# A change to a kernel

A Trainium2 kernel in Tile. Each change is traced through the code before it is run; then its result is given, and at the end why.

## The inputs

From the reference program:

~~~python
D_MODEL = 2048
BATCH = 1
SEQ = 256
DEPTH = 1
SGU_WIDTH = D_MODEL // 2
SGU_CHUNK = 128
SGU_GROUPS = 8
SGU_GROUP_DIM = SGU_WIDTH // SGU_GROUPS
HY_WIDTH = D_MODEL // 2
HY_ORDER = 2
HY_SHORT = 3
HY_EMB = 33
HY_BANDS = (HY_EMB - 1) // 2
HY_FILTER_HIDDEN = 64
HY_DIRS = 2
HY_DECAY_TARGET = 1e-2
HY_FAST_DECAY = 0.3
HY_SLOW_DECAY = 1.5
HY_FILTER_INIT_SCALE = 0.05
N_BRANCHES = 2
D_FF = 4 * D_MODEL
IN_WIDTH = 2 * SGU_WIDTH + (HY_ORDER + 1) * HY_WIDTH + N_BRANCHES * D_MODEL
N_MOD = 6
DEEPNORM_ALPHA = (2.0 * DEPTH) ** 0.25
DEEPNORM_BETA = (8.0 * DEPTH) ** -0.25
LN_EPS = 1e-5
DEPTH_2 = 2
PLE_DIM = 256
POOL_EXPAND = 2
E_POOL = POOL_EXPAND * D_MODEL
POOL_WINDOWS = (2, 4, 8, 16)
N_POOL_GROUPS = len(POOL_WINDOWS)
G_POOL = E_POOL // N_POOL_GROUPS
N_HEADS = D_MODEL // 128
Q_RANK = 512
KV_RANK = 512
NOPE_DIM = 128
ROPE_DIM = 64
V_DIM = 128
QK_DIM = NOPE_DIM + ROPE_DIM
E_MLA = N_HEADS * V_DIM
ROPE_THETA = 10000.0
Q_BLOCK = 128
NEG_INF = -1e30
def setup_inputs(seed=0):
    out = dict(first_inputs(seed))
    for name, value in second_inputs(seed + 1).items():
        if name != "x":
            out[name + "_2"] = value
    return out
def setup_inputs(seed=0):
    import zlib
    import numpy as np
    out = dict(_drawn_inputs(seed))
    spreads = {}
    factors = {'b_ada': 4.589,
     'b_in': 8.0,
     'sgu_ln_g': 8.0,
     'sgu_ln_b': 8.0,
     'sgu_b': 8.0,
     'hy_conv_b': 8.0,
     'hy_w1': 5.372,
     'hy_b1': 8.0,
     'hy_w2': 4.528,
     'hy_b2': 8.0,
     'hy_freq': 8.0,
     'hy_w3': 4.513,
     'b_o': 4.278,
     'b_m1': 8.0,
     'b_m2': 3.976,
     'post_norm_2': 2.74,
     'pool_scale_2': 3.306,
     'mla_q_norm_2': 5.577,
     'mla_kv_norm_2': 3.804,
     'ple_norm_2': 23.172}
    for name, (base, spread) in spreads.items():
        noise = np.random.default_rng([zlib.crc32(name.encode()), seed]).standard_normal(out[name].shape)
        drawn = base * np.exp(spread * noise) if base else spread * noise
        out[name] = __import__('jax').numpy.asarray(drawn.astype(out[name].dtype))
    for name, factor in factors.items():
        out[name] = (out[name] * factor).astype(out[name].dtype)
    return out
~~~

## The kernel

This version passes the check below. Parts that the changes do not touch are left out, as marked.

~~~python
import math
from collections import deque
from contextlib import ExitStack
import numpy as np
import concourse.bass as bass
import concourse.tile as tile
from concourse import mybir
from concourse._compat import with_exitstack
F32 = mybir.dt.float32
F32R = mybir.dt.float32r
I32 = mybir.dt.int32
AF = mybir.ActivationFunctionType
ALU = mybir.AluOpType
MUL, ADD, SUB = ALU.mult, ALU.add, ALU.subtract
P = 128
T = 256
D = 2048
# ... lines 18 to 43 left out
    def __init__(self, hi, lo, w=T):
        self.hi, self.lo, self.w = hi, lo, w
    def h(self, kt):
        return self.hi[kt // 8][:, kt % 8, :]
    def l(self, kt):
        return self.lo[kt // 8][:, kt % 8, :]
# ... lines 50 to 54 left out
def kernel_body(ctx: ExitStack, tc: tile.TileContext, A, dbg=None, stop=None):
    nc = tc.nc
    act, vec, pool, pe = nc.scalar, nc.vector, nc.gpsimd, nc.tensor
    cp = ctx.enter_context(tc.tile_pool(name="cp", bufs=1))
    wraw = ctx.enter_context(tc.tile_pool(name="wraw", bufs=3))
    wsp = ctx.enter_context(tc.tile_pool(name="wsp", bufs=3))
    bigp = ctx.enter_context(tc.tile_pool(name="bigp", bufs=13))
# ... lines 62 to 67 left out
    def nm(s):
        uid[0] += 1
        return f"{s}_{uid[0]}"
    def big(shape, dt=F32, n="b"):
        return bigp.tile(shape, dt, name=nm(n), tag="big")
    def m2(shape, dt=F32, n="m2"):
        return m2p.tile(shape, dt, name=nm(n), tag="m2")
    def m1(shape=(P, T), dt=F32, n="m1"):
        return m1p.tile(list(shape), dt, name=nm(n), tag="m1")
    def mmps(n="mm"):
        return psum.tile([P, 2, T], F32, name=nm(n), tag="mm")
    def axps(shape=(P, 2, T), n="ax"):
        return psum.tile(list(shape), F32, name=nm(n), tag="ax")
    def big16(dt, n):
        return [big([P, 8, T], dt, n), big([P, 8, T], dt, n)]
    def newact(n, kts=16, w=T):
        if kts == 16:
            return Act([big([P, 8, w], F32R, n + "h") for _ in range(2)],
                       [big([P, 8, w], F32R, n + "l") for _ in range(2)], w)
        return Act([big([P, 8, T], F32R, n + "h")], [big([P, 8, T], F32R, n + "l")])
    def rank_one(a, i, c_):
        for t in range(2):
            src = c_[:, 8 * t:8 * t + 8]
            act.activation(a.hi[t][:, :, T + i], src, AF.Copy)
            vec.tensor_sub(a.lo[t][:, :, T + i], src, a.hi[t][:, :, T + i])
    def tiny(n):
        return tinyp.tile([P, 4], F32, name=nm(n), tag="tiny")
    def k16(t, kt):
        return t[kt // 8][:, kt % 8, :]
    def bcast(ap1d, n):
        return bass.AP(tensor=ap1d.tensor, offset=ap1d.offset, ap=[[0, P], [1, n]])
    def dump(name, ap):
        if dbg and name in dbg:
            nc.gpsimd.dma_start(dbg[name], ap)
    def dump16(name, t):
        if dbg and name in dbg:
# ... lines 104 to 112 stand in the diff
        return V[:, VOFF[name] + i:VOFF[name] + i + n]
    ones = cp.tile([P, P], F32, name="ones")
    vec.memset(ones, 1.0)
# ... lines 116 to 119 left out
    epsrms = cp.tile([P, 1], F32, name="epsrms")
    vec.memset(epsrms, RMS_EPS)
    halfpi = cp.tile([P, 1], F32, name="halfpi")
# ... lines 123 to 128 stand in the diff
        pe.matmul(ps, ones[0:1, :], crow[:, 512 * i:512 * i + 512], start=True, stop=True)
        act.activation(cond[:, 512 * i:512 * i + 512], ps, AF.Silu)
    items = []
    def w_items(name, idxs=None, cols_=2048):
        ap = A[name]
        for i in (range(ap.shape[0]) if idxs is None else idxs):
            items.append(("w", ap[i], cols_))
    modA = cp.tile([P, 16, 2], F32, name="modA")
# ... lines 137 to 162 stand in the diff
                credit -= 1
    items = head + merged
    nb_ = 0
    for q in range(4):
# ... lines 167 to 171 left out
        for j in range(16):
            items.append(("w", A["w_m2"][16 * q + j], 2048))
            if q == 0 and j == 8:
# ... lines 175 to 188 stand in the diff
    for g in range(4):
        w_items("w_uq", [g])
        w_items("w_uqpe", [g], 1024)
        w_items("w_uk", [g])
        w_items("w_uv", [g])
        w_items("w_min", range(9 + 4 * g, 13 + 4 * g))
# ... lines 195 to 201 stand in the diff
            self.sp = 0
            self.raw = {}
# ... lines 204 to 228 stand in the diff
        def pump_one(self):
            if self.sp < len(items) and len(self.ready) < S:
                self.process()
        def pump(self):
            while self.sp < len(items) and len(self.ready) < S:
                self.process()
        def get(self):
            while not self.ready:
                self.process()
            return self.ready.popleft()
    ws = Stream()
    bgq = deque()
    def bg():
        while bgq:
            try:
                next(bgq[0])
                return
            except StopIteration:
                bgq.popleft()
    def drain():
        while bgq:
            bg()
    def mm3(ps, w1, w2, a, kt, start, stop_):
        pe.matmul(ps, w1, a.h(kt), start=start, stop=False)
        pe.matmul(ps, w1, a.l(kt), start=False, stop=False)
        pe.matmul(ps, w2, a.h(kt), start=False, stop=stop_)
# ... lines 255 to 257 left out
    def post(fn, n=0):
        later.append([n, fn])
    def run_later(everything=False):
# ... lines 261 to 267 left out
    def end_job(last=False, nstep=1, pump=True):
        if last:
            run_later(True)
        for _ in range(nstep):
            bg()
        if pump:
            ws.pump()
        run_later()
    def job(a, nkt, evac, k0=0, nstep=1, nb=None, last=False, hook=None, pump=True):
        hi, lo = ws.get()
        nb = nb or 16 // nkt
        for pr in range(max(1, nb // 2)):
# ... lines 280 to 285 left out
            if hook and pr == hook[0]:
                hook[1]()
# ... lines 288 to 297 stand in the diff
                    kt == 0, kt == 15)
        def evac(self, evacs):
            for e, ps in zip(evacs, self.ps):
                e(0, flat(ps)[:, 0:self.a.w])
            end_job()
    def jobs_k(a, evacs, mid=None):
        kj = KJobs(a, len(evacs))
        for kt in range(16):
# ... lines 306 to 308 left out
        kj.evac(evacs)
    def pipe(n, stages):
        for i in range(n + len(stages) - 1):
# ... lines 312 to 329 stand in the diff
    act.dma_start(skips, A["hy_skip"])
    FT = big([P, 4, 2, T], F32, "FT")
    act.dma_start(FT[:, 2:4], A["dft"][:, 2:4])
    Cu, NSu = FT[:, 2], FT[:, 3]
# ... lines 334 to 340 stand in the diff
            ps = axps((P, 512), "dl")
            pe.matmul(ps, ones[0:1, :], drow[:, 512 * i:512 * i + 512], start=True, stop=True)
            for tt in range(2):
# ... lines 344 to 346 left out
        vec.tensor_scalar(k, a, INV_2PI, MAGIC, op0=MUL, op1=ADD)
        vec.tensor_scalar(k, k, MAGIC, None, op0=SUB)
        for c_ in (C1, C2, C3):
# ... lines 350 to 352 left out
    def kgen():
        prev = fe
        for l in range(2):
            ps = axps((P, 512), "mlp")
            rows = 64 if l == 0 else P
# ... lines 358 to 360 left out
            reduce_2pi(a, [rows, T])
            h_ = m1([rows, T], F32, "mlph")
            act.activation(h_, a, AF.Sin)
# ... lines 364 to 378 stand in the diff
                pool.tensor_add(kc[:, tt, :], hw[:, 0, :], hw[:, 1, :])
                pool.tensor_sub(kd[:, tt, :], hw[:, 0, :], hw[:, 1, :])
            pool.tensor_add(kc[0:1, 0, :], kc[0:1, 0, :], skips[0:1, i, :])
            kcd[i] = (kc, kd)
        def spectra(i):
            kps[i] = []
            for M, s_ in zip((Cu, NSu), kcd.pop(i)):
                ps = axps(n="kps")
# ... lines 387 to 391 left out
        def keep(i):
            q, o = divmod(i, 2)
            if o == 0:
# ... lines 395 to 444 stand in the diff
        dst = cv[c][:, b, :]
        def e(_, ps):
            zt = m1(n="zt")
            act.activation(zt, ps, AF.Identity, bias=col("b_h", i))
            def f():
                act.activation(dst, zt, AF.Identity, bias=col("cb", i), scale=col("cw1", i))
                vec.scalar_tensor_tensor(dst[:, 1:], zt[:, :T - 1], col("cw0", i), dst[:, 1:], op0=MUL, op1=ADD)
                z2 = m1(n="z2")
                act.activation(z2, zt, AF.Identity, scale=col("cw2", i))
                pool.tensor_add(dst[:, :T - 1], dst[:, :T - 1], z2[:, 1:])
            post(f)
        return e
    def hyena(q, cv):
        src = cv[0]
        for o in range(2):
# ... lines 460 to 484 left out
            Y = big([P, 2, 2, 2, T], F32R, "Y")
# ... lines 486 to 501 left out
            if o == 1:
                dump(f"hy_{q}", y)
                act.activation(YB.hi[0][:, 2 * q:2 * q + 2, :], y, AF.Copy)
# ... lines 505 to 530 stand in the diff
        for kg_ in range(4):
            hi, lo = ws.get()
            for kl in range(4):
# ... lines 534 to 540 left out
            if kg_ == 3:
                for tt in range(2):
                    d = vn[:, tt, nh * 512:nh * 512 + 512]
# ... lines 544 to 550 stand in the diff
            mv = m1([P, 3], F32, "mv")
            for i in range(2):
                vec.bn_stats(st[:, i, :], vn[:, tt, i * 512:i * 512 + 512])
            vec.bn_aggr(mv[:, 0:2], st)
            act.activation(mv[:, 2:3], mv[:, 1:2], AF.Sqrt, bias=epsln)
            vec.reciprocal(mv[:, 2:3], mv[:, 2:3])
            vec.tensor_scalar(vn[:, tt, :], vn[:, tt, :], mv[:, 0:1], mv[:, 2:3], op0=SUB, op1=MUL)
# ... lines 558 to 566 stand in the diff
        for g in range(8):
            ps = axps(n="sg")
# ... lines 569 to 574 left out
            split(SG[0], g, t)
            if g in (1, 3, 5, 6):
                yield
# ... lines 578 to 597 stand in the diff
            for kt in range(8):
# ... lines 599 to 610 stand in the diff
        def __init__(self, mean):
            self.mean = mean
            self.s1 = m1(n="S1") if mean else None
            self.s2 = m1(n="S2")
            self.first = True
        def add(self, d, last=False):
# ... lines 617 to 627 left out
        def rstd(self, n, eps):
            ps = axps(n="st")
# ... lines 630 to 644 left out
    class LNorm:
        def __init__(self, dt_, a, g, extra=None):
            self.d, self.a, self.g, self.extra = dt_, a, g, extra
            self.st = Stats(True)
# ... lines 649 to 661 left out
            def f():
                scaled_split(self.a, j, d, self.g[:, j:j + 1])
                self.st.add(d, j == 15)
                if self.extra:
                    self.extra(j, d)
            post(f)
        def finish(self):
            self.mu, self.r = self.st.rstd(D, epsln)
            self.mr = m1(n="mr")
            vec.tensor_mul(self.mr, self.mu, self.r)
# ... lines 672 to 678 stand in the diff
    B2 = cp.tile([P, 16], F32, name="B2")
# ... lines 680 to 689 stand in the diff
            x_ = k16(rt, j)
            act.activation(x_, x_, AF.Identity, bias=gbo[:, j:j + 1], scale=ALPHA)
# ... lines 692 to 697 stand in the diff
    accb = cp.tile([P, 16], F32, name="accb")
    pool.tensor_scalar(acca, cols("ln1_g", 0, 16), ALPHA, None, op0=MUL)
    pool.tensor_scalar(accb, cols("ln1_b", 0, 16), ALPHA, None, op0=MUL)
# ... lines 701 to 705 left out
    XG = None
    for q in range(4):
# ... lines 708 to 753 left out
                pool.tensor_add(modB[:, 48:64], modB[:, 48:64], cols("b_ada_b", 48, 16))
# ... lines 755 to 760 left out
        if q == 3:
# ... lines 762 to 767 left out
            XG = newact("xg", w=T + 2)
# ... lines 769 to 795 left out
    hres = facc
# ... lines 797 to 801 left out
        for o, s_ in ((pa[:, 0, :], ln2.st.s1), (pa[:, 1, :], ln2.st.s2), (pb[:, 0, :], s3),
                      (pb[:, 1, :], s45[:, 0, :]), (pc[:, 0, :], s45[:, 1, :])):
# ... lines 804 to 808 left out
        act.activation(rs2, rs2, AF.Sqrt, bias=epsln)
        act.activation(mr1, mu2, AF.Identity, scale=gs[:, 1:2])
# ... lines 811 to 818 left out
        act.activation(rr, rr, AF.Sqrt, bias=gs[:, 2:3])
# ... lines 820 to 823 left out
    for i in range(4):
        kj = KJobs(XG, 1)
# ... lines 826 to 834 stand in the diff
        pool.tensor_mul(d, d, rs2)
        act.activation(d, d, AF.Identity, bias=col("ln2_b", j), scale=col("ln2_g", j))
# ... lines 837 to 841 left out
        act.activation(b, mr1, AF.Identity, scale=pc[:, 0:1])
        vec.scalar_tensor_tensor(b, rr, pc[:, 1:2], b, op0=MUL, op1=SUB)
        pool.tensor_add(out, out, b)
    def warm(f):
        t = tiny("warm")
        act.activation(t[:, 0:1], epsrms, f)
    def load_p(l):
        pt = big([P, 2, T], F32, "pt")
        pool.dma_start(pt, A["p"][l])
        ph, pl = big([P, 2, T], F32R, "ph"), big([P, 2, T], F32R, "pl")
        act.activation(ph, pt, AF.Copy)
        vec.tensor_sub(pl, pt, ph)
        return Act([ph], [pl])
# ... lines 855 to 857 left out
    for s_ in pads:
        for t in s_:
            pool.memset(t[:, 0:16], 0.0)
    oacc = None
    PLs = {}
    def u_jobs(g):
        wn = WINDOWS[g]
        PL = PLs[g] = newact("pl", 8)
        def ue(j):
            def e(_, ps):
# ... lines 868 to 876 left out
                def f():
                    t = m1(n="pl")
                    vec.scalar_tensor_tensor(t, src[:, 16:], 1.0 / wn, u[:, 16:], op0=MUL, op1=SUB)
                    split(PL, j, t)
                post(f, 1 if g > 1 else 0)
            return e
        j0 = 0
# ... lines 884 to 921 stand in the diff
                t = m1(n="sgz")
                ln_evac(ps, t)
                def f():
                    act.activation(sg[:, j, :], t, AF.Silu)
                    if g < 2:
# ... lines 927 to 933 stand in the diff
                    j = 2 * c_ + b
# ... lines 935 to 941 stand in the diff
            def e(pr, ps):
                i = 8 * c_ + 2 * pr
# ... lines 944 to 979 stand in the diff
        def ge(j):
            def e(_, ps):
                t = m1(n="gt")
                vec.tensor_mul(t, ps, r2)
# ... lines 984 to 991 stand in the diff
                        scaled_split(XN, j, h_, col("pre1", j))
                        st3.add(h_)
                    else:
                        nc.sync.dma_start(A["out"][:, j, :], h_)
# ... lines 996 to 1002 stand in the diff
        end_job()
        for j in range(4, 16):
            job(XP, 16, ge(j), last=j == 15)
        return XN, st3
    XN, st = ple(0, st, oacc, True, PA)
# ... lines 1008 to 1025 left out
    rin = [None]
    kraw = m1(n="kraw")
    LT = newact("lat", 8)
# ... lines 1029 to 1036 stand in the diff
            t = m1(n="lt")
            vec.tensor_mul(t, ps, rin[0])
            def f():
                scaled_split(LT, i, t, col("qn" if s_ else "kvn", i % 4))
                if i % 4 == 0:
                    stq[s_] = Stats(False)
                stq[s_].add(t)
# ... lines 1044 to 1075 left out
        job(XN, 16, lat_e(i), last=i == 7)
# ... lines 1077 to 1127 left out
        for s_ in range(6):
# ... lines 1129 to 1135 left out
    OG = Act([], [])
    def og_half(i):
        OG.hi.append(big([P, 8, T], F32R, "ogh"))
        OG.lo.append(big([P, 8, T], F32R, "ogl"))
    def og_split(j):
        def s0(k):
# ... lines 1142 to 1148 stand in the diff
        def qe(pr, ps):
            vec.tensor_mul(qk[:, 0, 2 * pr:2 * pr + 2, :], ps, two(rq[0]))
        def pqe(pr, ps):
# ... lines 1152 to 1158 left out
        job(LT, 4, qe, k0=4, hook=(0, get_rq) if gi == 0 else None)
        job(LT, 4, pqe, k0=4, nb=2)
        job(LT, 4, ke)
        hi, lo = ws.get()
        vt = [m2([P, 512], F32, "vt") for _ in range(2)]
        pst = [mmps("v") for _ in range(2)]
        for tt in range(2):
# ... lines 1166 to 1176 left out
        for j in range(4):
            if j == 1:
                drain()
                bgq.append(attn(gi, qk, pq, vt))
            def e(_, ps, j=j):
                t = m1(n="gz")
                vec.tensor_mul(t, ps, rin[0])
# ... lines 1184 to 1206 stand in the diff
    return v.T
def _pack_a(w):
    k, n = w.shape
# ... lines 1210 to 1217 left out
def _consts():
# ... lines 1219 to 1224 left out
    dft = np.ascontiguousarray(m.reshape(4, 2, P, T).transpose(2, 0, 1, 3))
# ... lines 1226 to 1229 left out
    feats = np.concatenate([tl[None], np.cos(ang), -np.sin(ang)]).astype(np.float32)
    lo_, hi_ = math.log(1e-2) / 1.5, math.log(1e-2) / 0.3
    deltas = np.abs(np.linspace(lo_, hi_, 1024, dtype=np.float32))
# ... lines 1233 to 1242 left out
    return dict(dft=dft, feats=feats, deltas=deltas[None, :], negt=-tl, invc=invc, mask=mask, sel=sel,
                ident=np.eye(P, dtype=np.float32), invf=invf)
def _layout(i):
    f = {k: np.asarray(v) for k, v in i.items()}
    c = _consts()
    w_in, b_in = f["w_in"][0], f["b_in"][0]
    out = {}
    out["x"] = np.ascontiguousarray(f["x"][0].T.reshape(16, P, T).transpose(1, 0, 2))
# ... lines 1251 to 1256 stand in the diff
    out["w_gb"] = _pack_a(w_in[:, 7168:])
    ab = np.stack([f["w_branch_a"][0], f["w_branch_b"][0]]).reshape(2, 8, P, 16, P)
# ... lines 1259 to 1313 left out
    A = {n: nc.dram_tensor(f"in_{n}", a.shape, mybir.dt.from_np(a.dtype), kind="ExternalInput").ap()
         for n, a in arrays.items()}
# ... lines 1316 to 1321 left out
~~~

## The check

Each version is built for the chip and then run in the instruction-level simulator with its race detector on. The run must end, and the outputs must be finite and agree with the reference within bounds. A version can fail by a data race, a semaphore race, a deadlock, NaN or inf, wrong values, a read of memory that it has not written, or a refusal by the build. The simulator fills memory that was never written with NaN and refuses most reads of bytes that still belong to an earlier tile. Tile gives a tile its slot at its first write; tiles of one tag take their slots in the order in which the code first writes them, while other ready work may be reordered; a deadlock over slots is found when the kernel is built.

## Change 1, to the kernel above

~~~diff
--- before.py
+++ after.py
@@ -104,9 +104,7 @@
             for i in range(2):
                 nc.gpsimd.dma_start(dbg[name][:, 8 * i:8 * i + 8, :], t[i])
     V = cp.tile([P, NVEC], F32, name="V")
-    act.dma_start(V, A["vecs"])
     ident = cp.tile([P, P], F32, name="ident")
-    act.dma_start(ident, A["ident"])
     def col(name, i=0):
         return V[:, VOFF[name] + i:VOFF[name] + i + 1]
     def cols(name, i, n):
@@ -123,6 +121,13 @@
     vec.memset(halfpi, HALF_PI)
     crow = big([1, D], F32, "crow")
     nc.sync.dma_start(crow, A["c"][None, :])
+    hw12 = m1([P, 195], F32, "hw12")
+    act.dma_start(hw12, A["hy_mlp"])
+    fe = m1([33, T], F32, "fe")
+    nc.sync.dma_start(fe, A["feats"])
+    drow = big([1, 1024], F32, "drow")
+    act.dma_start(drow, A["deltas"])
+    nc.sync.dma_start(V, A["vecs"])
     cond = big([P, D], F32, "cond")
     for i in range(4):
         ps = axps((P, 512), "cb")
@@ -137,26 +142,33 @@
     modB = cp.tile([P, 64], F32, name="modB")
     adaA = [("a", A["w_ada"][16 + k], modA[:, k, 0:1]) if s == 0 else ("a", A["w_ada"][k], modA[:, k, 1:2])
             for k in range(16) for s in range(2)]
-    adaB = [("a", A["w_ada"][32 + i], modB[:, i:i + 1]) for i in range(64)]
+    adaB = [("a", A["w_ada"][32 + i], modB[:, i:i + 1])
+            for r_ in (0, 32, 16, 48) for i in range(r_, r_ + 16)]
+    EARLY = (11, 13, 17, 19, 24, 26, 28, 30)
     zh_order = [c * 8 + 2 * q + b for q in range(4) for c in range(3) for b in range(2)]
     for i_, it in enumerate(adaA):
         items.append(it)
-        if i_ in (19, 22, 25):
-            w_items("w_zh", [zh_order[(i_ - 19) // 3]])
-    w_items("w_zh", zh_order[3:])
+        if i_ + 1 in EARLY:
+            w_items("w_zq", [EARLY.index(i_ + 1)])
+        elif i_ == 30:
+            w_items("w_zh", zh_order[6:7])
+    w_items("w_zh", zh_order[7:])
     w_items("w_zv")
-    w_items("w_zu")
+    w_items("w_zu", range(2, 8))
     for j in range(16):
         w_items("w_ga", [j])
         w_items("w_gb", [j])
-        w_items("w_ab", [j])
+        if j:
+            w_items("w_ab", [j - 1])
+    w_items("w_ab", [15])
     w_items("w_o")
-    head, tail = items[:35], items[35:]
+    head, tail = items[:41], items[41:]
     merged, ai, credit = [], 0, 0.0
+    RATE = (0.67, 0.3, 0.53, 0.5)
     for n_, it in enumerate(tail):
         merged.append(it)
-        if n_ < 84:
-            credit += 0.58
+        if n_ < 95:
+            credit += RATE[0] if n_ < 17 else RATE[1] if n_ < 31 else RATE[2] if n_ < 79 else RATE[3]
             while credit >= 1 and ai < 48:
                 merged.append(adaB[ai])
                 ai += 1
@@ -175,14 +187,13 @@
                 items.append(adaB[48 + nb_])
                 nb_ += 1
     assert ai == 48 and nb_ == 16
-    for g in range(5):
-        if g < 4:
-            w_items("w_pin", range(8 * g, 8 * g + 8))
-        if g:
+    for g in range(4):
+        w_items("w_pin", range(8 * g, 8 * g + 8))
+        if g in (1, 2):
             w_items("w_pout", range(8 * g - 8, 8 * g))
-        if g < 4:
-            w_items("w_pin", range(32 + 8 * g, 40 + 8 * g))
-            w_items("w_grp", range(4 * g, 4 * g + 4))
+        w_items("w_pin", range(32 + 8 * g, 40 + 8 * g))
+        w_items("w_grp", range(4 * g, 4 * g + 4))
+    w_items("w_pout", range(16, 32))
     w_items("w_proj", [0, 1])
     w_items("w_gate", range(16))
     w_items("w_min", range(9))
@@ -195,7 +206,8 @@
     w_items("w_mout")
     w_items("w_proj", [2, 3])
     w_items("w_gate", range(16, 32))
-    RAW, S = 3, 3
+    RAW, S, DEEP = 3, 3, 12
+    EARLY_END = 40
     class Stream:
         def __init__(self):
             self.dp = 0
@@ -204,25 +216,31 @@
             self.ready = deque()
             self.ahead()
         def ahead(self):
-            while self.dp < len(items) and self.dp < self.sp + (3 * RAW if self.dp < 18 else RAW):
+            while self.dp < len(items) and self.dp < self.sp + (3 * RAW if self.dp < DEEP else RAW):
                 it = items[self.dp]
                 w = it[2] if it[0] == "w" else D
-                tag = ("raw", "hi", "lo")[self.dp % 3] if self.dp < 18 else "raw"
+                tag = ("raw", "hi", "lo")[self.dp % 3] if self.dp < DEEP else "raw"
                 t = (wraw if tag == "raw" else wsp).tile([P, w], F32, name=nm("raw"), tag=tag)
                 nc.sync.dma_start(t, it[1])
                 self.raw[self.dp] = t
                 self.dp += 1
-        def process(self):
+        def process(self, spare=False, eng=vec):
             it = items[self.sp]
             raw = self.raw.pop(self.sp)
             if it[0] == "a":
                 vec.scalar_tensor_tensor(raw, raw, 1.0, cond, op0=MUL, op1=MUL, accum_out=it[2])
             else:
                 w = it[2]
-                hi = wsp.tile([P, w], F32R, name=nm("hi"), tag="hi")
-                lo = wsp.tile([P, w], F32R, name=nm("lo"), tag="lo")
-                act.activation(hi, raw, AF.Copy)
-                vec.tensor_sub(lo, raw, hi)
+                if spare:
+                    hi, lo = big([P, w], F32R, "hi"), big([P, w], F32R, "lo")
+                else:
+                    hi = wsp.tile([P, w], F32R, name=nm("hi"), tag="hi")
+                    lo = wsp.tile([P, w], F32R, name=nm("lo"), tag="lo")
+                if self.sp < EARLY_END:
+                    vec.tensor_copy(hi, raw)
+                else:
+                    act.activation(hi, raw, AF.Copy)
+                eng.tensor_sub(lo, raw, hi)
                 self.ready.append((hi, lo))
             self.sp += 1
             self.ahead()
@@ -288,10 +306,10 @@
             evac(pr, ps if nb > 1 else flat(ps)[:, 0:a.w])
         end_job(last, nstep, pump)
     class KJobs:
-        def __init__(self, a, n):
+        def __init__(self, a, n, alloc=None):
             self.a = a
             self.cs = [ws.get() for _ in range(n)]
-            self.ps = [mmps() for _ in range(n)]
+            self.ps = [(alloc or mmps)() for _ in range(n)]
         def step(self, kt):
             for (hi, lo), ps in zip(self.cs, self.ps):
                 mm3(flat(ps)[:, 0:self.a.w], hi[:, kt * P:kt * P + P], lo[:, kt * P:kt * P + P], self.a, kt,
@@ -312,18 +330,13 @@
             for s_ in reversed(range(len(stages))):
                 if 0 <= i - s_ < n:
                     stages[s_](i - s_)
+            yield
     def split(a, kt, src):
         act.activation(a.h(kt), src, AF.Copy)
         vec.tensor_sub(a.l(kt), src, a.h(kt))
     def scaled_split(a, kt, src, g):
         act.activation(a.ht(kt), src, AF.Identity, scale=g)
         vec.scalar_tensor_tensor(a.lt(kt), src, g, a.ht(kt), op0=MUL, op1=SUB)
-    fe = m1([33, T], F32, "fe")
-    act.dma_start(fe, A["feats"])
-    hw12 = m1([P, 195], F32, "hw12")
-    act.dma_start(hw12, A["hy_mlp"])
-    drow = big([1, 1024], F32, "drow")
-    act.dma_start(drow, A["deltas"])
     w3 = big([P, 2, 2, 2, T], F32, "w3")
     act.dma_start(w3, A["hy_w3"])
     skips = big([1, 8, T], F32, "skips")
@@ -334,7 +347,6 @@
     xt = big16(F32, "xt")
     for i in range(2):
         act.dma_start(xt[i], A["x"][:, 8 * i:8 * i + 8, :])
-    act.dma_start(FT[:, 0:2], A["dft"][:, 0:2])
     win = big([P, 2, 1024], F32, "win")
     def make_window():
         for i in range(2):
@@ -364,15 +376,18 @@
             prev = h_
             yield
         h2t = prev
-        kcd, kps = {}, {}
-        def filters(i):
+        hps, kcd, kps = {}, {}, {}
+        def taps(i):
             q, o = divmod(i, 2)
             rows = slice(64 * (q // 2), 64 * (q // 2) + 64)
+            hps[i] = [axps(n="hs") for _ in range(2)]
+            for tt in range(2):
+                pe.matmul(hps[i][tt], h2t[rows, tt * P:(tt + 1) * P], w3[rows, q % 2, o], start=True, stop=True)
+        def filters(i):
+            q = i // 2
             kc = m2([P, 2, T], F32, "kc")
             kd = m2([P, 2, T], F32, "kd")
-            for tt in range(2):
-                ps = axps(n="hs")
-                pe.matmul(ps, h2t[rows, tt * P:(tt + 1) * P], w3[rows, q % 2, o], start=True, stop=True)
+            for tt, ps in enumerate(hps.pop(i)):
                 hw = m2([P, 2, T], F32, "hw")
                 act.activation(hw, ps, AF.Copy)
                 pool.tensor_mul(hw, hw, win[:, tt:tt + 1, q * T:(q + 1) * T].to_broadcast([P, 2, T]))
@@ -395,50 +410,79 @@
                 Kq.append(big([P, 2, 2, 2, T], F32, "K"))
             for ri, ps in enumerate(kps.pop(i)):
                 act.activation(Kq[q][:, o, ri], ps, AF.Copy)
-        for i in range(10):
-            if i >= 2:
-                keep(i - 2)
-                yield
+        for i in range(9):
+            if i < 8:
+                taps(i)
+            if i:
+                spectra(i - 1)
+            yield
             if i < 8:
                 filters(i)
                 yield
-            if 1 <= i < 9:
-                spectra(i - 1)
+            if i:
+                keep(i - 1)
                 yield
     pool.tensor_scalar(cols("b_ada_a", 0, 32).rearrange("p (k s) -> p k s", s=2)[:, :, 0:1],
                        cols("b_ada_a", 0, 32).rearrange("p (k s) -> p k s", s=2)[:, :, 0:1], 1.0, None, op0=ADD)
     bA = cols("b_ada_a", 0, 32).rearrange("p (k s) -> p k s", s=2)
     H = newact("h")
+    kg = kgen()
+    for _ in range(2):
+        next(kg)
     make_window()
-    kg = kgen()
-    kj = None
     n_ada = 0
+    early_ps = [mmps("zq") for _ in range(4)]
+    zrow = m1([1, P], F32, "zrow")
+    vec.memset(zrow, 0.0)
+    for ps in early_ps:
+        pe.matmul(ps, zrow, ones[0:1, None, :].to_broadcast([1, 4, P]), start=True, stop=False)
+    live = []
+    have = -1
+    def early(limit):
+        for ch in live:
+            kq, h_, hi, lo = ch[:4]
+            while ch[4] < 4 and 4 * kq + ch[4] <= have and limit:
+                limit -= 1
+                for b in range(4):
+                    ps = early_ps[2 * h_ + b // 2][:, b % 2, :]
+                    o = (4 * b + ch[4]) * P
+                    kt = 4 * kq + ch[4]
+                    mm3(ps, hi[:, o:o + P], lo[:, o:o + P], H, kt, False, kt == 15 and b % 2 == 1)
+                ch[4] += 1
+        live[:] = [ch for ch in live if ch[4] < 4]
+    def low(kt):
+        nonlocal have
+        vec.tensor_sub(H.l(kt), k16(xt, kt), H.h(kt))
+        have = kt
+    n_w = 0
     while n_ada < 32:
         is_a = items[ws.sp][0] == "a"
         ws.process()
         if not is_a:
+            if n_w < 8:
+                live.append([n_w // 2, n_w % 2, *ws.get(), 0])
+            n_w += 1
             continue
         n_ada += 1
+        early(2)
         next(kg, None)
-        if n_ada % 2 == 0:
-            kt = n_ada // 2 - 1
-            vec.tensor_add(modA[:, kt, :], modA[:, kt, :], bA[:, kt, :])
-            xk = k16(xt, kt)
-            act.activation(xk, xk, AF.Identity, bias=modA[:, kt, 1:2], scale=modA[:, kt, 0:1])
-            split(H, kt, xk)
-            if n_ada == 28:
-                kj = KJobs(H, 3)
-                for k_ in range(14):
-                    kj.step(k_)
-            elif n_ada > 28:
-                kj.step(kt)
+        kt = n_ada // 2 - 1
+        if n_ada % 2 == 1:
+            if kt >= 0:
+                low(kt)
+            continue
+        vec.tensor_add(modA[:, kt, :], modA[:, kt, :], bA[:, kt, :])
+        xk = k16(xt, kt)
+        vec.tensor_scalar(xk, xk, modA[:, kt, 0:1], modA[:, kt, 1:2], op0=MUL, op1=ADD)
+        vec.tensor_copy(H.h(kt), xk)
+    act.dma_start(FT[:, 0:2], A["dft"][:, 0:2])
+    act.dma_start(ident, A["ident"])
+    low(15)
+    early(99)
     for _ in kg:
         pass
     dump16("h", xt)
     CH = big([P, 2, 2, 2, T], F32R, "CH")
-    for i in range(2):
-        act.activation(CH[:, i, 0], FT[:, i], AF.Copy)
-        vec.tensor_sub(CH[:, i, 1], FT[:, i], CH[:, i, 0])
     YB = newact("yb", 8)
     def zh_evac(cv, q, c, b):
         i = c * 8 + 2 * q + b
@@ -505,26 +549,39 @@
                 vec.tensor_sub(YB.lo[0][:, 2 * q:2 * q + 2, :], y, YB.hi[0][:, 2 * q:2 * q + 2, :])
             src = y
             yield
+    def u_evac(j):
+        def e(_, ps):
+            act.activation(ut[:, j, :], ps, AF.Gelu, bias=col("b_u", j))
+        return e
+    ut = big([P, 8, T], F32, "ut")
     for q in range(4):
-        cv = []
+        cv = [m2([P, 2, T], F32, f"cv{c}") for c in range(3)]
         for c in range(3):
-            cv.append(m2([P, 2, T], F32, f"cv{c}"))
             for b in range(2):
-                if q == 0 and 2 * c + b < 3:
-                    if 2 * c + b == 2:
-                        kj.evac([zh_evac(cv, 0, 0, 0), zh_evac(cv, 0, 0, 1), zh_evac(cv, 0, 1, 0)])
-                    continue
-                job(H, 16, zh_evac(cv, q, c, b))
+                if q:
+                    job(H, 16, zh_evac(cv, q, c, b))
+                else:
+                    zh_evac(cv, q, c, b)(0, early_ps[c][:, b, :])
+            if q == 0:
+                run_later()
+                if c < 2:
+                    ws.pump_one()
+        if q == 0:
+            for i in range(2):
+                act.activation(CH[:, i, 0], FT[:, i], AF.Copy)
+                vec.tensor_sub(CH[:, i, 1], FT[:, i], CH[:, i, 0])
+            for b in range(2):
+                u_evac(b)(0, early_ps[3][:, b, :])
         bgq.append(hyena(q, cv))
     if stop == "hy":
         drain()
         return
-    rows1 = big([P, 2, 1024], F32, "rows1")
-    rows2 = big([P, 2, 1024], F32, "rows2")
-    for t, i, n in ((rows1, 0, "b_v"), (rows1, 1, "sgu_ln_g"), (rows2, 0, "sgu_ln_b"), (rows2, 1, "sgu_b")):
-        pool.dma_start(t[:, i, :], bcast(A[n], 1024))
-    wst = big([P, 8, P], F32, "wst")
-    pool.dma_start(wst, A["sgu_w"])
+    def rows(*names):
+        t = big([P, 2, 1024], F32, "rows")
+        for i, n in enumerate(names):
+            pool.dma_start(t[:, i, :], bcast(A[n], 1024))
+        return t
+    rows1 = rows("b_v", "sgu_ln_g")
     vn = big([P, 2, 1024], F32, "vn")
     for nh in range(2):
         pst = [axps((P, 512), "zv") for _ in range(2)]
@@ -544,7 +601,11 @@
                     vec.tensor_add(d, pst[tt], rows1[:, 0, nh * 512:nh * 512 + 512])
                     act.activation(d, d, AF.Gelu)
             end_job()
-    drain()
+            if nh == 1 and kg_ == 1:
+                drain()
+                rows2 = rows("sgu_ln_b", "sgu_b")
+                wst = big([P, 8, P], F32, "wst")
+                pool.dma_start(wst, A["sgu_w"])
     def sgu_norm():
         for tt in range(2):
             st = m1([P, 2, 6], F32, "bst")
@@ -558,9 +619,7 @@
             vec.tensor_mul(vn[:, tt, :], vn[:, tt, :], rows1[:, 1, :])
             vec.tensor_add(vn[:, tt, :], vn[:, tt, :], rows2[:, 0, :])
             yield
-    ut = big([P, 8, T], F32, "ut")
     def sgu_mix():
-        yield
         yield
         SG.append(newact("s", 8))
         dump("vn", vn)
@@ -578,20 +637,12 @@
     SG = []
     bgq.append(sgu_norm())
     bgq.append(sgu_mix())
-    for j in range(8):
-        def e(_, ps, j=j):
-            act.activation(ut[:, j, :], ps, AF.Gelu, bias=col("b_u", j))
-        job(H, 16, e)
+    for j in range(2, 8):
+        job(H, 16, u_evac(j))
     MX = None
-    for j in range(16):
-        sab = m2([P, 2, T], F32, "sab")
-        for s_, n in ((0, "b_ga"), (1, "b_gb")):
-            def e(_, ps, s_=s_, n=n, j=j, sab=sab):
-                act.activation(sab[:, s_, :], ps, AF.Sigmoid, bias=col(n, j))
-            job(H, 16, e)
-        if j == 0:
-            drain()
-            MX = newact("mx")
+    sabs = []
+    def branch(j, last=False):
+        sab = sabs[j]
         hi, lo = ws.get()
         ps = mmps("ab")
         for s_, a in ((0, SG[0]), (1, YB)):
@@ -599,12 +650,26 @@
                 o = (s_ * 8 + kt) * P
                 mm3(ps[:, s_, :], hi[:, o:o + P], lo[:, o:o + P], a, kt, kt == 0, kt == 7)
         vec.tensor_mul(sab, sab, ps)
-        def f(j=j, sab=sab):
+        def f():
             t = m1(n="mix")
             vec.tensor_add(t, sab[:, 0, :], sab[:, 1, :])
             split(MX, j, t)
         post(f)
-        end_job(j == 15, 0)
+        end_job(last, 0)
+    for j in range(16):
+        sab = m2([P, 2, T], F32, "sab")
+        for s_, n in ((0, "b_ga"), (1, "b_gb")):
+            def e(_, ps, s_=s_, n=n, j=j, sab=sab):
+                act.activation(sab[:, s_, :], ps, AF.Sigmoid, bias=col(n, j))
+            job(H, 16, e)
+        sabs.append(sab)
+        if j == 0:
+            continue
+        if j == 1:
+            drain()
+            MX = newact("mx")
+        branch(j - 1)
+    branch(15, True)
     if stop == "mix":
         return
     class Stats:
@@ -672,7 +737,8 @@
     rt = big16(F32, "rt")
     for i in range(2):
         pool.dma_start(rt[i], A["x"][:, 8 * i:8 * i + 8, :])
-    pool.tensor_add(modB[:, 0:48], modB[:, 0:48], cols("b_ada_b", 0, 48))
+    pool.tensor_add(modB[:, 0:16], modB[:, 0:16], cols("b_ada_b", 0, 16))
+    pool.tensor_add(modB[:, 32:48], modB[:, 32:48], cols("b_ada_b", 32, 16))
     gbo = cp.tile([P, 16], F32, name="gbo")
     pool.tensor_mul(gbo, modB[:, 0:16], cols("b_o", 0, 16))
     A2 = cp.tile([P, 16], F32, name="A2")
@@ -680,10 +746,12 @@
     pool.tensor_scalar(modB[:, 32:48], modB[:, 32:48], 1.0, None, op0=ADD)
     pool.tensor_mul(A2, modB[:, 32:48], cols("ln1_g", 0, 16))
     pool.tensor_mul(B2, modB[:, 32:48], cols("ln1_b", 0, 16))
-    pool.tensor_add(B2, B2, modB[:, 16:32])
     H2 = newact("h2", w=T + 2)
     rank_one(H2, 0, A2)
-    rank_one(H2, 1, B2)
+    def shift_col():
+        pool.tensor_add(modB[:, 16:32], modB[:, 16:32], cols("b_ada_b", 16, 16))
+        pool.tensor_add(B2, B2, modB[:, 16:32])
+        rank_one(H2, 1, B2)
     ln1 = LNorm(rt, H2, A2)
     for j in range(16):
         def e(_, ps, j=j):
@@ -692,6 +760,8 @@
             vec.scalar_tensor_tensor(x_, ps, modB[:, j:j + 1], x_, op0=MUL, op1=ADD)
             ln1.added(j)
         job(MX, 16, e, last=j == 15)
+        if j == 13:
+            shift_col()
     if stop == "ln1":
         return
     acca = cp.tile([P, 16], F32, name="acca")
@@ -826,9 +896,10 @@
         for kt in range(16):
             kj.step(kt)
         first4 += kj.ps
-        ws.pump_one()
         if i == 0:
             norms()
+        if i < 3:
+            ws.pump_one()
     def x2_part(j):
         d = k16(hres, j)
         pool.tensor_sub(d, d, mu2)
@@ -884,38 +955,34 @@
         if g == 0:
             for j, ps in enumerate(first4):
                 ue(j)(0, flat(ps)[:, 0:T + 2])
-                if j == 1:
+                if j % 2 == 1:
                     ws.pump_one()
                     run_later()
             end_job()
             j0 = 4
         for j in range(j0, 8):
             job(XG, 16, ue(j))
-    for g in range(5):
+    Ys = {}
+    def out_jobs(g, last):
+        for c_ in range(8):
+            def e(_, ps, c_=c_):
+                o = oacc[c_ // 4][:, 2 * (c_ % 4):2 * (c_ % 4) + 2, :]
+                if g == 0:
+                    act.activation(o, ps, AF.Copy)
+                else:
+                    vec.tensor_add(o, o, ps)
+                if g == 3:
+                    for b in range(2):
+                        st.add(o[:, b, :], c_ == 7)
+            job(Ys[g], 8, e, last=last and c_ == 7)
+    for g in range(4):
         if g == 2:
             dump16("x2", hres)
-        if g < 4:
-            u_jobs(g)
-        if g:
+        u_jobs(g)
+        if g in (1, 2):
             if g == 1:
                 oacc = big16(F32, "oacc")
-            if g == 4:
-                st = Stats(False)
-                PA = load_p(0)
-                warm(AF.Sqrt)
-            for c_ in range(8):
-                def e(_, ps, c_=c_):
-                    o = oacc[c_ // 4][:, 2 * (c_ % 4):2 * (c_ % 4) + 2, :]
-                    if g == 1:
-                        act.activation(o, ps, AF.Copy)
-                    else:
-                        vec.tensor_add(o, o, ps)
-                    if g == 4:
-                        for b in range(2):
-                            st.add(o[:, b, :], c_ == 7)
-                job(Y, 8, e, last=c_ == 7)
-        if g == 4:
-            break
+            out_jobs(g - 1, True)
         sg = big([P, 8, T], F32, "sg")
         for j in range(8):
             def e(_, ps, j=j):
@@ -927,7 +994,7 @@
                         x2_part(8 * g + j)
                 post(f)
             job(XG, 16, e)
-        Y = newact("y", 8)
+        Y = Ys[g] = newact("y", 8)
         for c_ in range(4):
             def e(_, ps, c_=c_):
                 for b in range(2):
@@ -935,7 +1002,12 @@
                     t = m1(n="yt")
                     vec.scalar_tensor_tensor(t, ps[:, b, :], col("scale", 8 * g + j), sg[:, j, :], op0=MUL, op1=MUL)
                     split(Y, j, t)
-            job(PLs[g], 8, e, last=c_ == 3)
+            job(PLs[g], 8, e, last=c_ == 3 and g < 3)
+    out_jobs(2, False)
+    st = Stats(False)
+    PA = load_p(0)
+    warm(AF.Sqrt)
+    out_jobs(3, True)
     def ple(l, st, oacc, nxt, PA):
         proj = big16(F32, "proj")
         def pe_(c_):
@@ -944,36 +1016,47 @@
                 act.activation(proj[i // 8][:, i % 8:i % 8 + 2, :], ps, AF.Copy)
             return e
         r = []
-        job(PA, 2, pe_(0), hook=(2, lambda: r.append(st.rstd(D, epsrms))))
+        def norm():
+            r.append(st.rstd(D, epsrms))
+            ws.process(True, pool)
+        job(PA, 2, pe_(0), hook=(2, norm), pump=False)
+        ws.process(eng=pool)
         r = r[0]
         XP = newact("xp")
         st2 = Stats(False)
-        job(PA, 2, pe_(1), pump=False)
-        kjs = [KJobs(XP, 2)]
+        kjs = []
         def c0(j):
             o = k16(oacc, j)
             vec.scalar_tensor_tensor(o, o, col(f"post{l}", j), r, op0=MUL, op1=MUL)
-            (pool if j % 2 else vec).tensor_add(k16(hres, j), k16(hres, j), o)
+            (pool if j % 4 == 3 and j > 8 else vec).tensor_add(k16(hres, j), k16(hres, j), o)
         def c1(j):
             act.activation(XP.h(j), k16(hres, j), AF.Identity, scale=col(f"ple{l}", j))
         def c2(j):
             h_ = k16(hres, j)
             vec.scalar_tensor_tensor(XP.l(j), h_, col(f"ple{l}", j), XP.h(j), op0=MUL, op1=SUB)
+            if j == 4:
+                ws.process(eng=pool)
+            if j in (0, 2, 6):
+                kjs.append(KJobs(XP, 1))
+                for k_ in range(j):
+                    kjs[-1].step(k_)
             for kj in kjs:
                 kj.step(j)
-            if j == 3:
-                ws.pump_one()
-                kjs.append(KJobs(XP, 1))
-                for k_ in range(4):
-                    kjs[1].step(k_)
         def c3(j):
             st2.add(k16(hres, j), j == 15)
-        pipe(16, [c0, c1, c2, c3])
+        steps = pipe(16, [c0, c1, c2, c3])
+        def lead():
+            next(steps)
+            next(steps)
+        job(PA, 2, pe_(1), hook=(5, lead), pump=False)
+        for _ in steps:
+            pass
         ws.pump_one()
-        r2 = st2.rstd(D, epsrms)
-        kjs.append(KJobs(XP, 1))
+        kl = KJobs(XP, 1)
         for kt in range(16):
-            kjs[2].step(kt)
+            kl.step(kt)
+            if kt == 7:
+                r2 = st2.rstd(D, epsrms)
         dump16(f"hp{l}", hres)
         XN = newact("xn") if nxt else None
         st3 = Stats(False) if nxt else None
@@ -984,8 +1067,9 @@
                 def f():
                     act.activation(t, t, AF.Sigmoid)
                     h_ = k16(hres, j)
-                    pool.tensor_mul(t, t, k16(proj, j))
-                    pool.tensor_add(h_, h_, t)
+                    eng = vec if j == 15 else pool
+                    eng.tensor_mul(t, t, k16(proj, j))
+                    eng.tensor_add(h_, h_, t)
                 def f2():
                     h_ = k16(hres, j)
                     if nxt:
@@ -996,7 +1080,7 @@
                 post(f)
                 post(f2, 1)
             return e
-        pss = kjs[0].ps + kjs[1].ps + kjs[2].ps
+        pss = [kj.ps[0] for kj in kjs] + kl.ps
         for j in range(4):
             ge(j)(0, pss[j][:, 0, :])
             ws.pump_one()
@@ -1029,8 +1113,10 @@
     stq = [None, None]
     def kpe_e(_, ps):
         act.activation(kraw, ps, AF.Copy)
-        rin[0] = st.rstd(D, epsrms)
-        vec.tensor_mul(kraw, kraw, rin[0])
+        def f():
+            rin[0] = st.rstd(D, epsrms)
+            vec.tensor_mul(kraw, kraw, rin[0])
+        post(f)
     def lat_e(i):
         s_ = i // 4
         def e(_, ps):
@@ -1142,7 +1228,8 @@
             act.activation(OG.h(j + k), k16(ot, j + k), AF.Copy)
         def s1(k):
             vec.tensor_sub(OG.l(j + k), k16(ot, j + k), OG.h(j + k))
-        pipe(4, [s0, s1])
+        for _ in pipe(4, [s0, s1]):
+            pass
     for gi in range(4):
         qk = big([P, 2, 4, T], F32, "qk")
         pq = m2([P, 2, T], F32, "pq")
@@ -1184,23 +1271,37 @@
                 def f():
                     act.activation(sgm[:, gi % 2, j, :], t, AF.Silu)
                 post(f)
-            job(XN, 16, e, last=j == 3, nstep=2 if gi == 3 else 1)
+            job(XN, 16, e, last=j == 3)
             if gi == 3 and j < 2:
                 og_split(4 * j)
     og_half(1)
     og_split(8)
+    ws.process(True, pool)
+    kj, kl = KJobs(OG, 2), KJobs(OG, 1)
+    for k_ in (kj, kl):
+        for kt in range(12):
+            k_.step(kt)
+            if k_ is kj and kt in (5, 11):
+                bg()
     drain()
     dump16("og", ot)
-    og_split(12)
     oacc = big16(F32, "oacc")
     st = Stats(False)
+    def oe(j):
+        def e(_, ps):
+            act.activation(k16(oacc, j), ps, AF.Copy)
+            st.add(k16(oacc, j), j == 15)
+        return e
+    og_split(12)
+    for kt in range(12, 16):
+        kj.step(kt)
+        kl.step(kt)
     PA = load_p(1)
     warm(AF.Sqrt)
-    for j in range(16):
-        def e(_, ps, j=j):
-            act.activation(k16(oacc, j), ps, AF.Copy)
-            st.add(k16(oacc, j), j == 15)
-        job(OG, 16, e, last=j == 15)
+    kj.evac([oe(0), oe(1)])
+    kl.evac([oe(2)])
+    for j in range(3, 16):
+        job(OG, 16, oe(j), last=j == 15)
     ple(1, st, oacc, False, PA)
 def _vc(v):
     v = np.asarray(v).reshape(-1, P)
@@ -1251,6 +1352,9 @@
     out["c"] = f["c"][0]
     out["w_ada"] = np.ascontiguousarray(f["w_ada"][0].T).reshape(96, P, D)
     out["w_zh"] = _pack_a(w_in[:, 2048:5120])
+    zh0 = w_in[:, 2048:5120].reshape(D, 3, 1024)[:, :, :256].reshape(D, 768)
+    zq = np.concatenate([zh0, w_in[:, :256]], axis=1).reshape(4, 4, P, 2, 4, P).transpose(0, 3, 2, 4, 1, 5)
+    out["w_zq"] = np.ascontiguousarray(zq).reshape(8, P, 2048)
     out["w_zv"] = _pack_b(w_in[:, 1024:2048])
     out["w_zu"] = _pack_a(w_in[:, :1024])
     out["w_ga"] = _pack_a(w_in[:, 5120:7168])
~~~

### Trace

1. The hunks, in order.
 - V, ident, fe, hw12 and drow loads move. Their tiles are in `cp`, `m1` and `big`.
 - Items gain `w_zq`. adaB is permuted, `w_ab` lags one j, and the `w_pout` order changes.
 - The Stream gets `DEEP`=12 and `process(spare, eng)`. `KJobs` gets `alloc`, and `pipe` becomes a generator.
 - kgen is split into taps, filters, spectra and keep.
 - The first eight output blocks accumulate in four `mm` banks, `early_ps`.
 - `ut` and CH move, rows2 and wst load later, `branch` is delayed, and `shift_col` is new.
 - `out_jobs` is new, ple is reordered, `kpe_e` posts its work, mout starts early, and the host packs `w_zq`.

2. Is the item list consistent?
 - EARLY puts 8 zq items after ada numbers 11, 13, 17, 19, 24, 26, 28 and 30, and one zh item after 31. So 32+8+1 = 41 matches `head = items[:41]`.
 - The tail holds 17+8+6+48+16 = 95 weights.
 - Credits are 11.39, +4.2 = 15.59, +25.44 = 41.03. At 0.5 each, 48 is reached on the 14th `w_o` item (48.03), so `assert ai == 48` holds.
 - `ga, gb, ab[j-1]` and final `w_ab [15]` match `branch(j - 1)` and `branch(15, True)`.
 - zh gets are 18 for q=1..3, and zu gets are 6.

3. Are modB columns complete before use?
 - The permuted order produces 0..15 and 32..47 first. Credit reaches 32 about 31 items into the ga/gb/ab run, before the adds.
 - Columns 16..31 end after `w_o[13]`. Before job 13, ready holds w13, w14 and w15, so that item has been processed when `if j == 13: shift_col()` traces. The FFN reads H2 later.

4. Bits in the early banks.
 - `pe.matmul(ps, zrow, ones[0:1, None, :].to_broadcast([1, 4, P]), start=True, stop=False)` covers 128 × 512 fp32, one whole bank, with 0·1. Every later `mm3` has start False and adds.
 - Only this one start exists per bank, so the two halves do not clear each other. The Trainium skill's PSUM page warns that a second `first_mm` in a bank and quadrant clears another group's bits; none occurs.
 - The stop flag comes at kt 15 with b odd, last in each bank. The free sizes are 4·128 = 2·256.

5. Packing.
 - `reshape(4,4,P,2,4,P).transpose(0,3,2,4,1,5)` gives (kq, h, P, b, kl, P), and the kernel reads offset `(4*b + ch[4])*P` with kq = n_w//2 and h = n_w%2. These agree.
 - h=0 feeds c=0 and c=1. h=1 feeds c=2 and u0, u1 in `early_ps[3]`. The evacuations use the same indices.

6. Can `early` read H too soon, or exhaust hi/lo slots?
 - n=2 writes H.h(0), and n=3 runs low(0). zq0 comes after n=11. At n=12 it takes kt 0 and 1, and at n=13 kt 2 and 3, with `have` = 5 at most.
 - Middle: zq4 after n=24. At n=25 `have` is 10, so kt 8 and 9. At n=26 it takes 10 and 11.
 - Last: at n=32 zq6 and zq7 take kt 14. Then `low(15)` and `early(99)` take kt 15.
 - zq6, zq7 and zh6 hold three hi and three lo slots, exactly the 3 bufs, with nothing further allocated before `early(99)`.

7. `big` slots (13) in the front, by first write.
 - At n=17, `keep(4)` writes K2 before low(7) is traced. Is that a cycle?
 - Live are cond, w3, skips, FT, xt 2, win, H.hi0, H.lo0, K0 and K1 = 11, so K2 is the 12th. H.hi1 at n=18 is the 13th.
 - H.lo1 at n=19 takes xt0's slot, free after low(7).
 - K3 comes at n=23, after filters(7) at n=22 ends win and skips.

8. Hyena, then sgu.
 - CH, cond, H 4, K 4 and ut make 11 once FT is split. Y makes 12.
 - YB's first writes follow the second product that uses K0. The hyena middle is left out, so its own tiles are not counted further.
 - rows2 and wst now follow the drain, when K and CH are gone.
 - SG: cond, H 4, YB 2, ut, vn, wst and rows2 = 11, plus 2 = 13, with rows1 finished in `sgu_norm`.
 - Does the removed yield let `sgu_mix` read an unwritten `ut`? Jobs j=2 and 3 run the norm steps, 4 the first yield, 5 does g 0–1, 6 does 2–3 and 7 does 4–5. Each ut column is already written.

9. `ax` use: taps(i) holds two and spectra(i-1) two. The pool's bufs are left out. `first4` in the earlier code already held four mm banks, and `early_ps` holds four until q=0 evacuates them.

10. FT[:, 0:2] is DMAed before CH reads it. Spectra read only Cu and NSu from FT[:, 2:4]. ident loads before `hyena` is queued. V is loaded before the first `cols` read.

11. Pool groups.
 - At g=3, live are XG 4, hres 2, oacc 2, Ys[2] 2, PL 2 and sg 1 = 13.
 - Y3's first write follows XG's last job. Where `pads` live is left out.
 - Weight order pin, pin, grp, then pout 16..31 matches `out_jobs(2)` and `out_jobs(3)`. `st` is bound before g == 3 uses it.

12. ple.
 - Entering, ready is proj0, proj1, gate0. `norm` adds gate1 in `big`, and then gate2 takes a hi slot.
 - nb is 8, so pr runs 0..3 and `hook=(5, lead)` does not fire by the printed test. `for _ in steps` then runs all 19 steps, so only overlap is lost.
 - Gets at j=0, 2 and 6 replay `range(j)` and then step j. gate3 at j=4 makes hi live gate0, gate2 and gate3 = 3. gate4 comes after gate0's last matmul.
 - Banks are 3+1 = 4. `big` holds hres 2, oacc 2, proj 2, spare 2 and XP 4 = 12, with PA done.
 - Gets total 3+1+12 = 16.
 - `pool.tensor_sub(lo, raw, hi)` stays in SBUF, legal for GpSimd.

13. `pipe` as generator: the printed callers, og_split and ple, both exhaust it.

14. `kpe_e` posts `rin[0]`, while `lat_e` reads it at its own evacuation. A job's `end_job` ends in `run_later()`, so the post runs before the next job. The line issuing kpe is left out.

15. Output projection.
 - Ready is mout0–2, with mout3 spare. KJobs take 0, 1 and 2, and no process occurs until `kj.evac`.
 - Steps 0..11 need OG 0..11. Heads 8–11 come from attn(2), finished before the `drain()` at gi=3, j=1. `drain()` precedes `og_split(12)`.
 - Up to three mm banks are held by `kj` and `kl` while attn(3) runs. Its PSUM tags are left out.

16. Weighing: no printed line gives a fault. The riskiest new access is the shared-bank accumulation in `early_ps`, closed by the single full-bank zero matmul with start=True. Slot counts reach 13 exactly in two places but do not exceed it, so a slot deadlock is the residual risk. The forecast is a pass.

Verdict before the run: it passes the check (chance of passing: 78 in 100).

### Result

The version passed the check.

## Why change 1 passed

A near version deadlocked:

~~~text
DeadlockException: Deadlock detected!
Tile Y_396_2812 (needed by I-2813, InstActivation from kernel.py::528) is waiting for a slot of tag 'big' of pool 'bigp' (bufs=13); all of that tag's slots are held by CH_165_1019, K_138_734, cond_5_102, hh_25_149, hh_26_150, hl_27_151, hl_28_152, rows1_378_2700, rows2_379_2701, ut_168_1026, wst_380_2706, ybh_166_1024, ybl_167_1025.
Tile raw_399_2821 (needed by I-2822, InstDMACopy from kernel.py::222) is waiting for a slot of tag 'raw' of pool 'wraw' (bufs=3); all of that tag's slots are held by raw_376_2693, raw_387_2745, raw_390_2751.
[cut]
~~~

From that version to this one (the hunks that bear on the fault; 17 others are left out):

~~~diff
--- before.py
+++ after.py
@@ -571,10 +577,10 @@
         drain()
         return
-    rows1 = big([P, 2, 1024], F32, "rows1")
-    rows2 = big([P, 2, 1024], F32, "rows2")
-    for t, i, n in ((rows1, 0, "b_v"), (rows1, 1, "sgu_ln_g"), (rows2, 0, "sgu_ln_b"), (rows2, 1, "sgu_b")):
-        pool.dma_start(t[:, i, :], bcast(A[n], 1024))
-    wst = big([P, 8, P], F32, "wst")
-    pool.dma_start(wst, A["sgu_w"])
+    def rows(*names):
+        t = big([P, 2, 1024], F32, "rows")
+        for i, n in enumerate(names):
+            pool.dma_start(t[:, i, :], bcast(A[n], 1024))
+        return t
+    rows1 = rows("b_v", "sgu_ln_g")
     vn = big([P, 2, 1024], F32, "vn")
     for nh in range(2):
@@ -596,5 +602,9 @@
                     act.activation(d, d, AF.Gelu)
             end_job()
-    drain()
+            if nh == 1 and kg_ == 1:
+                drain()
+                rows2 = rows("sgu_ln_b", "sgu_b")
+                wst = big([P, 8, P], F32, "wst")
+                pool.dma_start(wst, A["sgu_w"])
     def sgu_norm():
         for tt in range(2):
~~~

A tight place is the `big` tag (13 slots) while the last `hyena` still runs.

The near version named 13 holders: CH, one K, cond, four H halves, rows1, rows2, ut, wst and two YB halves. `Tile Y` waited. It wrote rows2 and wst before `drain()`. Their readers, `sgu_norm` and `sgu_mix`, are queued only after that drain, so neither slot could come free before hyena finished, and hyena needed Y. The raw wait in the same message is likely a follow-on.

Here only `rows1 = rows("b_v", "sgu_ln_g")` precedes. The lines `if nh == 1 and kg_ == 1:` and `drain()` come before `rows2` and `wst` are written. At the same point that leaves 11 holders, since `vn` is not in the message's list, and Y makes 12. `vn`, first written at nh 0, kg_ 3, makes at most 13 if a Y, K and CH are all live then: still a fit, provided the left-out hyena lines hold no further `big` tile. After the drain, K and CH are dead.

The deciding rule comes from the message and the stated slot behaviour: a tile gets its slot at first write, in code order within a tag, and the build refuses a cycle. No program exists for the near version, so nothing reaches a chip.

The trace in hindsight. The forecast was right. Step 8 decided it in part: "rows2 and wst now follow the drain" is the line that matters. But it never counted rows1 and vn beside K, CH and Y in the last hyena, which gives up to 13.

Step 16 is false: "Slot counts reach 13 exactly in two places". The trace's own steps 7, 8 and 11 each reach 13, so three, and the uncounted hyena point may be a fourth. It called `early_ps` the riskiest new access, but rightly left a slot deadlock as the residual risk.

Steps 8, 9, 11, 14 and 15 rested partly on left-out lines. The pass settles the doubts over slots, `ax` and attention PSUM tags, `pads` and the kpe order; the chip was not run.

To carry over. When a change moves the first write of a pooled tile relative to a `drain()` of queued generators, list every holder of that tag at the generator's own next allocation, including tiles whose readers are queued only after the drain.
